# A change to a kernel

A Trainium2 kernel in Tile. Each change is traced through the code before it is run; then its result is given, and at the end why.

## The inputs

From the reference program:

~~~python
D_MODEL = 1024
BATCH = 1
SEQ = 512
DEPTH = 2
MIX_WIDTH = D_MODEL
HEAD_DIM = 64
ATTN_WIDTH = D_MODEL // 2
N_Q_HEADS = ATTN_WIDTH // HEAD_DIM
N_KV_HEADS = N_Q_HEADS // 4
KV_WIDTH = N_KV_HEADS * HEAD_DIM
WINDOW = 128
BLOCK = 128
ROPE_THETA = 500000.0
ROPE_DIM = HEAD_DIM // 4
CONV_WIDTH = D_MODEL // 4
CONV_K = 3
POOL_WIDTH = D_MODEL // 4
POOL_WINDOWS = (2, 4, 8, 16)
POOL_GROUP = POOL_WIDTH // len(POOL_WINDOWS)
IN_WIDTH = ATTN_WIDTH + 2 * KV_WIDTH + 3 * CONV_WIDTH + POOL_WIDTH
IN_SPLITS = (ATTN_WIDTH,
             ATTN_WIDTH + KV_WIDTH,
             ATTN_WIDTH + 2 * KV_WIDTH,
             ATTN_WIDTH + 2 * KV_WIDTH + CONV_WIDTH,
             ATTN_WIDTH + 2 * KV_WIDTH + 2 * CONV_WIDTH,
             ATTN_WIDTH + 2 * KV_WIDTH + 3 * CONV_WIDTH)
PEER_HEADS = 8
PEER_NKEYS = 128
PEER_EXPERTS = PEER_NKEYS * PEER_NKEYS
PEER_QDIM = 256
PEER_TOPK = 16
PEER_CHUNK = 128
EPS = 1e-6
MASK_VALUE = -1e30
_drawn_inputs = setup_inputs
def setup_inputs(seed: int = 0) -> dict:
    key = jax.random.key(seed)
    ks = jax.random.split(key, 20)
    L, D = DEPTH, D_MODEL
    def nrm(k, shape, scale):
        return jax.random.normal(k, shape, jnp.float32) * scale
    return {
        "x": nrm(ks[0], (BATCH, SEQ, D), 1.0),
        "c": nrm(ks[1], (BATCH, D), 1.0),
        "positions": jnp.arange(SEQ, dtype=jnp.int32)[None, :]
                     + jax.random.randint(ks[2], (BATCH, 1), 0, 1024, dtype=jnp.int32),
        "norm1_g": 1.0 + nrm(ks[3], (L, D), 0.02),
        "norm2_g": 1.0 + nrm(ks[4], (L, D), 0.02),
        "w_ada": nrm(ks[5], (L, D, 6 * D), 0.5 * D ** -0.5),
        "b_ada": nrm(ks[6], (L, 6 * D), 0.02),
        "w_in": nrm(ks[7], (L, D, IN_WIDTH), D ** -0.5),
        "q_norm_g": 1.0 + nrm(ks[8], (L, HEAD_DIM), 0.02),
        "k_norm_g": 1.0 + nrm(ks[9], (L, HEAD_DIM), 0.02),
        "attn_sink": nrm(ks[10], (L, N_Q_HEADS), 0.5),
        "conv_w": nrm(ks[11], (L, CONV_K, CONV_WIDTH), CONV_K ** -0.5),
        "pool_w": nrm(ks[12], (L, len(POOL_WINDOWS), POOL_GROUP, POOL_GROUP), POOL_GROUP ** -0.5),
        "pool_scale": 1.0 + nrm(ks[13], (L, POOL_WIDTH), 0.1),
        "w_out": nrm(ks[14], (L, MIX_WIDTH, D), MIX_WIDTH ** -0.5),
        "peer_wq": nrm(ks[15], (L, D, PEER_HEADS * PEER_QDIM), D ** -0.5),
        "peer_keys": nrm(ks[16], (L, 2, PEER_NKEYS, PEER_QDIM // 2), (PEER_QDIM // 2) ** -0.5),
        "peer_u": nrm(ks[17], (L, PEER_EXPERTS, D), D ** -0.5),
        "peer_v": nrm(ks[18], (L, PEER_EXPERTS, D), PEER_HEADS ** -0.5),
    }
def setup_inputs(seed=0):
    import zlib
    import numpy as np
    out = dict(_drawn_inputs(seed))
    spreads = {}
    factors = {'norm1_g': 4.555,
     'norm2_g': 37.896,
     'q_norm_g': 31.676,
     'k_norm_g': 33.056,
     'attn_sink': 8.0,
     'pool_scale': 8.0}
    for name, (base, spread) in spreads.items():
        noise = np.random.default_rng([zlib.crc32(name.encode()), seed]).standard_normal(out[name].shape)
        drawn = base * np.exp(spread * noise) if base else spread * noise
        out[name] = __import__('jax').numpy.asarray(drawn.astype(out[name].dtype))
    for name, factor in factors.items():
        out[name] = (out[name] * factor).astype(out[name].dtype)
    return out
~~~

## The kernel

This version passes the check below. Parts that the changes do not touch are left out, as marked.

~~~python
import math
from contextlib import ExitStack
import numpy as np
import concourse.bass as bass
import concourse.tile as tile
from concourse import mybir
from concourse.masks import make_identity
F32 = mybir.dt.float32
F32R = mybir.dt.float32r
F16 = mybir.dt.float16
BF16 = mybir.dt.bfloat16
I32 = mybir.dt.int32
U32 = mybir.dt.uint32
AF = mybir.ActivationFunctionType
ALU = mybir.AluOpType
AX = mybir.AxisListType
PSUM = bass.MemoryType.PSUM
DRAM = bass.MemoryType.DRAM
P = 128
D = 1024
NC = 8
S = 512
DEPTH = 2
NH = 8
NKEY = 128
TOPK = 16
NPAIR = NH * TOPK
DT = 384
NIN = 14
NCHUNK = 128
EPS = 1e-6
MASKV = -1e30
THETA = 500000.0
GSC = 16384.0
AHEAD = 44
TB = 32
IG = 4
WR = 5
POOL_WINDOWS = (2, 4, 8, 16)
C_SELA = 0
C_ROT = C_SELA + 5 * 32
C_ICNT = C_ROT + 128
C_SELB = C_ICNT + 1024
C_MIX = C_SELB + 5 * 128
C_MASK = C_MIX
C_INVF = C_MASK + 384
C_END = C_INVF + 1
# ... lines 48 to 72 left out
class Build:
    def __init__(self, ctx, tc, A, out, depth=DEPTH, dbg=None):
# ... lines 75 to 82 left out
        self.cp = ctx.enter_context(tc.tile_pool(name="cp", bufs=1))
        self.wp = ctx.enter_context(tc.tile_pool(name="wp", bufs=2))
        self.psA = ctx.enter_context(tc.tile_pool(name="psA", bufs=2, space=PSUM))
        self.dp = ctx.enter_context(tc.tile_pool(name="dramp", bufs=1, space=DRAM))
    def n(self, s):
        self.uid += 1
        return f"{s}_{self.uid}"
    def bankA(self):
        return self.psA.tile([P, 512], F32, tag="A", name=self.n("pa"))
    def bank(self, pool, tag, bufs):
        return pool.tile([P, 512], F32, tag=tag, name=self.n("pb"), bufs=bufs)
    def tap(self, key, ap):
        if key in self.dbg:
            self.nc.sync.dma_start(self.dbg[key], ap)
    def setup(self):
        nc, cp, A = self.nc, self.cp, self.A
        t = lambda shape, dt, nm: cp.tile(shape, dt, name=nm, tag=nm)
# ... lines 100 to 137 left out
        dg = self.wp.tile([P, NC, P], F32, tag="wr", name="dg", bufs=WR)
# ... lines 139 to 145 left out
    def setup2(self, tp):
        nc, cp, A = self.nc, self.cp, self.A
        t = lambda shape, dt, nm: cp.tile(shape, dt, name=nm, tag=nm)
# ... lines 149 to 151 left out
        self.trig = self.dp.tile([2, P, S], F32, name="trig", tag="trig")
        tmp = lambda nm, w=S, dt=F32: tp.tile([P, w], dt, tag=nm, name=self.n(nm), bufs=1)
# ... lines 154 to 189 left out
    def ada_load(self, l, part, c, w=None):
        if c == 0:
            self.modp[l, part] = self.cp.tile([P, NC], F32, name=f"mod{l}_{part}", tag=f"mod{l}_{part}")
        if w is None:
            w = self.wp.tile([P, D], F32, tag="wr", name=self.n("adaw"), bufs=WR)
        self.nc.sync.dma_start(w, self.A["w_ada"][l, part * NC + c])
        return w
    def ada_col(self, l, part, c, w=None, pool=False):
        nc = self.nc
        if w is None:
            w = self.ada_load(l, part, c)
        if pool:
            nc.gpsimd.tensor_tensor(w, w, self.cact, ALU.mult)
            return
        nc.vector.scalar_tensor_tensor(w, w, 1.0, self.cact, ALU.mult, ALU.mult,
                                       accum_out=self.modp[l, part][:, c:c + 1])
    def ada_fix(self, l, part, c0, c1):
        nc = self.nc
        m = self.modp[l, part][:, c0:c1]
        b = self.par["b_ada", l][:, part * NC + c0:part * NC + c1]
        nc.vector.tensor_tensor(m, m, b, ALU.add)
        if part in (1, 4):
            g = self.par["norm1" if part == 1 else "norm2", l][:, c0:c1]
            nc.vector.scalar_tensor_tensor(m, m, 1.0, g, ALU.add, ALU.mult)
    def ada(self, l, first=0):
        for part in range(first, 6):
            for c in range(NC):
                self.ada_col(l, part, c)
                if c == NC - 1:
                    self.ada_fix(l, part, 0, NC)
                    self.ready_parts.add((l, part))
                yield
    def stream_init(self, items):
        self.items = items
        self.pos = 0
        self.ready = []
        self.half = []
        self.raws = []
    def prep_raw(self):
        if self.pos < len(self.items):
            raw = self.wp.tile([P, D], F32, tag="wr", name=self.n("wr"), bufs=WR)
            self.nc.sync.dma_start(raw, self.items[self.pos])
            self.pos += 1
            self.raws.append(raw)
    def prep_hi(self, hi=None):
        if not self.raws:
            self.prep_raw()
        if not self.raws:
            return
        raw = self.raws.pop(0)
        if hi is None:
            hi = self.wp.tile([P, D], F32R, tag="wh", name=self.n("wh"), bufs=3)
        self.nc.scalar.copy(hi, raw)
        self.half.append((raw, hi))
    def prep_lo(self, eng=None, lo=None):
        if not self.half:
            return
        raw, hi = self.half.pop(0)
        if lo is None:
            lo = self.wp.tile([P, D], F32R, tag="wl", name=self.n("wl"), bufs=3)
        (eng or self.nc.vector).tensor_tensor(lo, raw, hi.bitcast(F32), ALU.subtract)
        self.ready.append((hi, lo))
    def prep(self, eng=None):
        while len(self.half) + len(self.ready) < 2 and (self.raws or self.pos < len(self.items)):
            self.prep_hi()
        if not self.ready:
            self.prep_lo(eng)
    def take(self, eng=None):
        self.prep(eng)
        return self.ready.pop(0)
    def mm(self, ps, w, hh, hl, width, cs, first, last):
        nc = self.nc
        hi, lo = w
        for c in cs:
            wh = hi[:, c * P:(c + 1) * P]
            wl = lo[:, c * P:(c + 1) * P]
            nc.tensor.matmul(ps[:, :width], wh, hh[c][:, :width], start=c == first, stop=False)
            nc.tensor.matmul(ps[:, :width], wh, hl[c][:, :width], start=False, stop=False)
            nc.tensor.matmul(ps[:, :width], wl, hh[c][:, :width], start=False, stop=c == last)
    def chunk(self, ps, hh, hl, width, eng=None):
        w = self.take(eng)
        self.prep_hi()
        self.prep_lo(eng)
        self.mm(ps, w, hh, hl, width, range(NC), 0, NC - 1)
    def chunk_multi(self, pss, hh, hl, step, eng=None, spare=None):
        n = len(pss)
        while len(self.half) + len(self.ready) < n:
            self.prep_hi()
        while len(self.ready) < n:
            self.prep_lo(eng)
        ws = [self.ready.pop(0) for _ in range(n)]
        for c in range(NC):
# ... lines 282 to 284 left out
            if c == (3 if n < 3 else 5):
                hi, lo = spare or (None, None)
                self.prep_hi(hi)
                self.prep_lo(eng, lo)
    def tables(self):
        self.nc.scalar.preload_act_table_set("natural_log_exp_and_others")
    def rsqrt(self, alloc, ms, rows, out, eps=False):
        nc = self.nc
        a, r = alloc()[:rows], out[:rows]
        t = ms
        cut = [slice(0, S // 2), slice(S // 2, S)]
        if eps:
            t = alloc()[:rows]
            nc.vector.tensor_scalar(t, ms, EPS, None, ALU.add)
        for h in cut:
            nc.scalar.activation(a[:, h], t[:, h], AF.Ln)
        for h in cut:
            nc.scalar.activation(r[:, h], a[:, h], AF.Exp, scale=-0.5)
        for h in cut:
            nc.vector.tensor_tensor(a[:, h], r[:, h], r[:, h], ALU.mult)
        for h in cut:
            nc.vector.scalar_tensor_tensor(a[:, h], a[:, h], -0.5, t[:, h], ALU.mult, ALU.mult)
        for h in cut:
            nc.vector.scalar_tensor_tensor(r[:, h], a[:, h], 1.5, r[:, h], ALU.add, ALU.mult)
        return r
    def norm_eps(self, sq):
        self.nc.vector.tensor_scalar(sq, sq, EPS * NC, None, ALU.add)
    def norm_sum(self, ms, sq, first, last):
        self.nc.tensor.matmul(ms, self.onesD, sq, start=first, stop=last)
    def warm(self, ps, n):
        for _ in range(n):
            self.nc.tensor.matmul(ps, self.iota, self.iota4.rearrange("p a b -> p (a b)"), start=True, stop=True)
    def norm_apply(self, alloc, x, l, which):
        nc, hh, hl = self.nc, self.hh, self.hl
        gs = self.modp[l, 1 if which == 1 else 4]
        sh = self.modp[l, 0 if which == 1 else 3]
        def low(c, tmp):
            nc.vector.scalar_tensor_tensor(hl[:, c], tmp, sh[:, c:c + 1], hh[:, c].bitcast(F32),
                                           ALU.add, ALU.subtract)
        prev = None
        for c in range(NC):
            tmp = alloc()
            nc.vector.scalar_tensor_tensor(tmp, x[:, c], gs[:, c:c + 1], self.rn, ALU.mult, ALU.mult)
            nc.scalar.activation(hh[:, c], tmp, AF.Identity, bias=sh[:, c:c + 1])
            if prev is not None:
                low(c - 1, prev)
                yield
            prev = tmp
        low(NC - 1, prev)
        yield
    def mixer(self, l, ada):
        nc, tc, A, x = self.nc, self.tc, self.A, self.x
        hh, hl, hc, lc = self.hh, self.hl, self.hc, self.lc
        with tc.tile_pool(name=f"mix{l}", bufs=1) as mp, \
                tc.tile_pool(name=f"mixps{l}", bufs=4, space=PSUM) as psm:
            bankB = lambda: self.bank(psm, "B", 4)
            bankC = lambda: self.bank(psm, "C", 1)
            bankE = lambda: self.bank(psm, "E", 1)
            t = lambda shape, dt, nm, **k: mp.tile(shape, dt, tag=nm, name=self.n(nm), **k)
            tmp_ = lambda: t([P, S], F32, "tmp", bufs=4)
            ch = t([P, 4, S], F32R, "ch")
            cl = t([P, 4, S], F32R, "cl")
            if l == 0:
                for z in range(4):
                    nc.sync.dma_start(x[:, 2 * z:2 * z + 2], A["x"][:, 2 * z:2 * z + 2])
            cst = t([P, C_MIX], F32, "consts")
            self.selA = cst[:, C_SELA:C_SELA + 160].rearrange("p (i m) -> p i m", i=5)
            self.rot = cst[:, C_ROT:C_ROT + 128]
            self.icnt = cst[:, C_ICNT:C_ICNT + 1024].rearrange("p (c t) -> p c t", c=2)
            self.selB = cst[0:32, C_SELB:C_SELB + 640].rearrange("p (i m) -> p i m", i=5)
            trig = t([P, 2, S], F32, "trig")
            self.trig_sb = trig
            self.sinT, self.cosT = trig[:, 0], trig[:, 1]
            qk = t([P, 5, S], F32, "qk")
            vT = t([P, S], F32, "cy", bufs=2)
            v = t([P, 4, P], F32, "v")
            qkg = t([32, 2, P], F32, "qkg")
            sinkb = t([P, NH], F32, "sinkb")
            convw = t([P, 2, 3], F32, "convw")
            psc = t([P, 2], F32, "psc")
            pw = t([P, 2, P], F32, "pw")
            nc.gpsimd.memset(pw, 0.0)
            def loads():
                ld = nc.sync
                ld.dma_start(cst, A["consts"][:, 0:C_MIX])
                if l > 0:
                    ld.dma_start(trig, self.trig.rearrange("z p t -> p z t"))
                for i, nm in enumerate(("k_norm_g", "q_norm_g")):
                    for g in range(2):
                        ld.dma_start(qkg[:, i, g * 64:(g + 1) * 64], A[nm][l].partition_broadcast(32))
                ld.dma_start(sinkb, A["attn_sink"][l].partition_broadcast(P))
                ld.dma_start(convw, A["conv_w"][l])
                ld.dma_start(psc, A["pool_scale"][l])
                for gi in range(4):
                    o = (gi % 2) * 64
                    ld.dma_start(pw[o:o + 64, gi // 2, o:o + 64], A["pool_w"][l, gi])
            pre = lambda k: None
            ap1 = self.norm_apply(tmp_, x, l, 1)
            spare = None
            if l == 0:
                flat = lambda a: a.rearrange("p a b -> p (a b)")
                prs = [flat(t([P, 4, 384], F32, "pr", bufs=3))[:, 0:D] for _ in range(3)]
                ch_, qk_ = flat(ch), flat(qk)
                slots = [qk_[:, 0:D], qk_[:, D:2 * D], *prs, flat(trig), cst[:, 0:D]]
                slot = lambda k: slots[k if k < 7 else (k - 7) % 6]
                spare = (ch_[:, 0:D], ch_[:, D:2 * D])
                loaded, used = [0], [0]
                def col_load():
                    k = loaded[0]
                    if k < 2 * NC:
                        loaded[0] += 1
                        self.ada_load(0, k % 2, k // 2, slot(k))
                def col_use():
                    k = used[0]
                    if k < 2 * NC:
                        used[0] += 1
                        self.ada_col(0, k % 2, k // 2, slot(k), k % 2 == 0)
                def fix(c):
                    w = slot(2 * c)
                    nc.scalar.activation(w, w, AF.Copy, accum_out=self.modp[0, 0][:, c:c + 1])
                    for part in range(2):
                        self.ada_fix(0, part, c, c + 1)
                    while loaded[0] < 2 * NC and loaded[0] - (7 if loaded[0] < 13 else 6) <= 2 * c + 1:
                        col_load()
                for k in range(7):
                    col_load()
                    if k in (1, 3, 5, 6):
                        self.prep_raw()
                ms = bankC()
                for c in range(0, NC, 2):
                    sq = [tmp_(), tmp_()]
                    for z in range(2):
                        nc.scalar.activation(sq[z], x[:, c + z], AF.Square)
                    nc.vector.tensor_tensor(sq[0], sq[0], sq[1], ALU.add)
                    if c == 0:
                        self.norm_eps(sq[0])
                    self.norm_sum(ms, sq[0], c == 0, c == NC - 2)
                self.tables()
                for k in range(4):
                    col_use()
                self.prep_hi()
                self.prep_lo(nc.gpsimd)
                for c in range(2):
                    fix(c)
                self.rsqrt(tmp_, ms, P, self.rn)
                for k in range(2):
                    self.prep_hi()
                    self.prep_lo(nc.gpsimd)
                for k in range(2):
                    col_use()
                next(ap1)
                for k in range(2):
                    col_use()
                def step(c):
                    nonlocal pre
                    if c + 2 < NC:
                        fix(c + 2)
                    next(ap1, None)
                    for k in range(2):
                        col_use()
                    if c == 5:
                        pre = self.setup2(mp)
                        next(pre)
                        pre = self.stepper(pre)
                        loads()
            else:
                for k in range(2):
                    self.prep_raw()
                loads()
                step = lambda c: next(ap1, None)
            bg = self.stepper(ada)
            msq = bankC()
            sqs = {}
            def qk_raw(i, ps):
                sqs[i] = tmp_()
                if i % 2:
                    nc.scalar.activation(sqs[i], ps, AF.Square)
                nc.vector.tensor_copy(qk[:, i], ps)
                if i % 2 == 0:
                    nc.scalar.activation(sqs[i], ps, AF.Square)
            def qk_ms(i):
                nc.tensor.matmul(msq[:32], self.selA[:, i], sqs[i], start=i == 0, stop=i == 4)
            n0 = 3 if l == 0 else 2
            pss = [self.bankA(), self.bankA()] + ([bankB()] if l == 0 else [])
            self.chunk_multi(pss, hc, lc, step, nc.gpsimd, spare)
            next(ap1, None)
            for i in range(n0):
                qk_raw(i, pss[i])
            self.prep_hi()
            pre(1)
            todo = list(range(n0))
            for i in range(n0, 5):
                ps = self.bankA()
                self.chunk(ps, hc, lc, S, nc.gpsimd)
                for k in todo:
                    qk_ms(k)
                todo = [i]
                qk_raw(i, ps)
                pre(2)
                bg(2)
            self.tables()
            ps = self.bankA()
            self.chunk(ps, hc, lc, S, nc.gpsimd)
            qk_ms(4)
            nc.scalar.copy(vT, ps)
            gsel = t([32, 5, P], F32, "gsel")
            nc.vector.tensor_tensor(gsel[:, 0], self.selB[:, 0], qkg[:, 0], ALU.mult)
            nc.vector.tensor_tensor(gsel[:, 1:5], self.selB[:, 1:5],
                                    qkg[:, 1:2].broadcast_to([32, 4, P]), ALU.mult)
            r = self.rsqrt(tmp_, msq[:32], 32, t([P, S], F32, "rqk"), True)
            pre(9)
            def pool_in(c):
                ps = self.bankA()
                self.chunk(ps, hc, lc, S, None if c else nc.gpsimd)
                u = t([P, S + 16], F32, "pu", bufs=2)
                nc.gpsimd.memset(u, 0.0)
                nc.scalar.copy(u[:, 8:8 + S], ps)
                s2 = t([P, S + 16], F32, "ps2", bufs=1)
                s4 = t([P, S + 16], F32, "ps4", bufs=1)
                g = nc.gpsimd
                g.tensor_tensor(s2[:, 1:528], u[:, 0:527], u[:, 1:528], ALU.add)
                g.tensor_tensor(s4[:, 2:527], s2[:, 1:526], s2[:, 3:528], ALU.add)
                dst = t([P, S], F32, "pm", bufs=2)
                if c == 0:
                    g.tensor_tensor(dst[0:64], s2[0:64, 8:520], self.icnt[0:64, 0], ALU.mult)
                    g.tensor_tensor(dst[64:128], s4[64:128, 8:520], self.icnt[64:128, 0], ALU.mult)
                else:
                    s8 = t([P, S + 16], F32, "ps2", bufs=1)
                    s16 = t([P, S + 16], F32, "ps4", bufs=1)
                    g.tensor_tensor(s8[:, 4:525], s4[:, 2:523], s4[:, 6:527], ALU.add)
                    g.tensor_tensor(s16[64:128, 8:520], s8[64:128, 4:516], s8[64:128, 12:524], ALU.add)
                    g.tensor_tensor(dst[0:64], s8[0:64, 8:520], self.icnt[0:64, 1], ALU.mult)
                    g.tensor_tensor(dst[64:128], s16[64:128, 8:520], self.icnt[64:128, 1], ALU.mult)
                g.tensor_tensor(dst, dst, u[:, 8:520], ALU.subtract)
                return dst
            def pool_out(c, dst):
                ps = bankB()
                nc.tensor.matmul(ps, pw[:, c], dst, start=True, stop=True)
                nc.scalar.activation(ch[:, 2 + c], ps, AF.Copy, scale=psc[:, c:c + 1])
                nc.vector.scalar_tensor_tensor(cl[:, 2 + c], ps, psc[:, c:c + 1], ch[:, 2 + c].bitcast(F32),
                                               ALU.mult, ALU.subtract)
            def qk_norm(i):
                b = bankB()
                nc.tensor.matmul(b, gsel[:, i], r, start=True, stop=True)
                nc.vector.tensor_tensor(qk[:, i], qk[:, i], b, ALU.mult)
            def qk_rope(i):
                b = bankB()
                nc.tensor.matmul(b, self.rot, qk[:, i], start=True, stop=True)
                tmp = tmp_()
                nc.vector.tensor_tensor(tmp, b, self.sinT, ALU.mult)
                (nc.gpsimd if i > 1 else nc.vector).tensor_tensor(qk[:, i], qk[:, i], self.cosT, ALU.mult)
                nc.vector.tensor_tensor(qk[:, i], qk[:, i], tmp, ALU.add)
            us, convs = [], []
            def conv_gate(c):
                ps = self.bankA()
                self.chunk(ps, hc, lc, S)
                cc = t([P, S + 2], F32, "cc", bufs=2)
                nc.vector.memset(cc[:, 0:1], 0.0)
                nc.vector.memset(cc[:, S + 1:S + 2], 0.0)
                nc.scalar.copy(cc[:, 1:S + 1], ps)
                us.append(cc)
            def conv_mid(c):
                ps = self.bankA()
                self.chunk(ps, hc, lc, S)
                u = us[c]
                nc.vector.tensor_tensor(u[:, 1:S + 1], ps, u[:, 1:S + 1], ALU.mult)
                y = t([P, S], F32, "cy", bufs=2)
                nc.vector.tensor_scalar(y, u[:, 1:S + 1], convw[:, c, 1:2], None, ALU.mult)
                nc.vector.scalar_tensor_tensor(y, u[:, 0:S], convw[:, c, 0:1], y, ALU.mult, ALU.add)
                nc.vector.scalar_tensor_tensor(y, u[:, 2:S + 2], convw[:, c, 2:3], y, ALU.mult, ALU.add)
                convs.append(y)
            def conv_out(c):
                ps = self.bankA()
                self.chunk(ps, hc, lc, S)
                conv_end(c, ps)
            def conv_end(c, ps):
                y = convs[c]
                nc.vector.tensor_tensor(y, y, ps, ALU.mult)
                nc.scalar.copy(ch[:, c], y)
                nc.vector.tensor_tensor(cl[:, c], y, ch[:, c].bitcast(F32), ALU.subtract)
            pm0 = pool_in(0)
            bg(2)
            b = bankB()
            for j in range(4):
                nc.tensor.transpose(b[:, j * P:(j + 1) * P], vT[:, j * P:(j + 1) * P], self.ident)
            nc.scalar.copy(v.rearrange("p a b -> p (a b)"), b)
            pm1 = pool_in(1)
            bg(2)
            qk_norm(0)
            conv_gate(0)
            bg(1)
            qk_rope(0)
            qk_norm(1)
            conv_gate(1)
            bg(1)
            pool_out(0, pm0)
            qk_rope(1)
            qk_norm(2)
            conv_mid(0)
            bg(1)
            qk_rope(2)
            qk_norm(3)
            conv_mid(1)
            bg(1)
            pool_out(1, pm1)
            qk_rope(3)
            qk_norm(4)
            conv_out(0)
            bg(1)
            qk_rope(4)
            def span(n_):
                k0, k1 = max(n_ - 1, 0), min(n_ + 2, 4)
                return k0, k1, (k1 - k0) * P
            def att_scores(n_, g):
                k0, k1, w = span(n_)
                pb = g * 64
                mx = t([P, 4], F32, "mx", bufs=3)
                sc = []
                for j in range(4):
                    b = bankB()
                    nc.tensor.matmul(b[:, :w], qk[pb:pb + 64, 1 + j, n_ * P:(n_ + 1) * P],
                                     qk[pb:pb + 64, 0, k0 * P:k1 * P], start=True, stop=False)
                    outer = [kb for kb in range(k0, k1) if kb != n_]
                    for kb in outer:
                        nc.tensor.matmul(b[:, (kb - k0) * P:(kb - k0 + 1) * P], self.identb,
                                         self.maskb[:, (kb - n_ + 1) * P:(kb - n_ + 2) * P],
                                         start=False, stop=kb == outer[-1])
                    nc.vector.tensor_reduce(mx[:, j:j + 1], b[:, :w], AX.X, ALU.max)
                    sc.append(b)
                nm = t([P, 4], F32, "nm", bufs=3)
                sk = sinkb[:, g * 4:(g + 1) * 4]
                nc.vector.scalar_tensor_tensor(nm, mx, 0.125, sk, ALU.mult, ALU.max)
                es = t([P, 4], F32, "es", bufs=3)
                nc.vector.tensor_tensor(es, sk, nm, ALU.subtract)
                nc.vector.tensor_scalar(nm, nm, -1.0, None, ALU.mult)
                sm = t([P, 4], F32, "sm", bufs=3)
                pr = t([P, 4, 384], F32, "pr", bufs=3)
                for j in range(4):
                    nc.scalar.activation(pr[:, j, :w], sc[j][:, :w], AF.Exp, bias=nm[:, j:j + 1],
                                         scale=0.125, accum_out=sm[:, j:j + 1])
                nc.scalar.activation(es, es, AF.Exp)
                return pr, sm, es
            def att_norm(n_, pr, sm, es):
                w = span(n_)[2]
                nc.vector.tensor_tensor(sm, sm, es, ALU.add)
                nc.vector.reciprocal(sm, sm)
                for j in range(4):
                    if j < 2:
                        nc.vector.tensor_scalar(pr[:, j, :w], pr[:, j, :w], sm[:, j:j + 1], None, ALU.mult)
                    else:
                        nc.scalar.activation(pr[:, j, :w], pr[:, j, :w], AF.Copy, scale=sm[:, j:j + 1])
            def att_turn(n_, g, pr):
                pts = []
                for kb in range(span(n_)[2] // P):
                    b = bankE() if kb == 1 else self.bankA()
                    for j in range(4):
                        nc.tensor.transpose(b[:, j * P:(j + 1) * P], pr[:, j, kb * P:(kb + 1) * P], self.ident)
                    pt = t([P, 512], F32, "pt", bufs=3)
                    (nc.scalar.copy if kb == 1 else nc.vector.tensor_copy)(pt, b)
                    pts.append(pt)
                return pts
            def att_out(n_, g, pts, av):
                k0, pb = span(n_)[0], g * 64
                for kb, pt in enumerate(pts):
                    nc.tensor.matmul(av[pb:pb + 64], v[:, k0 + kb, pb:pb + 64], pt,
                                     start=kb == 0, stop=kb == len(pts) - 1)
            order = [(n_, g) for n_ in range(4) for g in range(2)]
            ps1, w1 = self.bankA(), self.take()
            self.prep_hi()
            self.prep_lo()
            self.mm(ps1, w1, hc, lc, S, range(4), 0, NC - 1)
            att = {0: att_scores(*order[0])}
            self.mm(ps1, w1, hc, lc, S, range(4, 8), 0, NC - 1)
            att_norm(order[0][0], *att[0])
            att[1] = att_scores(*order[1])
            conv_end(1, ps1)
            cat_h = hc[0:4] + [ch[:, c] for c in range(4)]
            cat_l = lc[0:4] + [cl[:, c] for c in range(4)]
            av, wo, pso, late = None, [], [], None
            for idx, (n_, g) in enumerate(order):
                pts = att_turn(n_, g, att.pop(idx)[0])
                if late:
                    late()
                    late = None
                if idx < 7:
                    att_norm(order[idx + 1][0], *att[idx + 1])
                if idx < 6:
                    att[idx + 2] = att_scores(*order[idx + 2])
                else:
                    wo.append(self.take(nc.gpsimd))
                    pso.append(self.bankA() if idx == 6 else bankB())
                    self.mm(pso[-1], wo[-1], cat_h, cat_l, S, range(4, 8), 4, -1)
                if g == 0:
                    av = bankC()
                att_out(n_, g, pts, av)
                bg(1)
                if g == 1:
                    dst = hh[:, 0:4, n_ * P:(n_ + 1) * P]
                    av4 = av.rearrange("p (a b) -> p a b", a=4)
                    def late(dst=dst, av4=av4, n_=n_):
                        nc.vector.tensor_copy(dst, av4)
                        nc.vector.tensor_tensor(hl[:, 0:4, n_ * P:(n_ + 1) * P], av4, dst.bitcast(F32),
                                                ALU.subtract)
            late()
            g1 = self.modp[l, 2]
            ms = bankC()
            for c in range(NC):
                if c < 2:
                    ps = pso[c]
                    self.mm(ps, wo[c], cat_h, cat_l, S, range(4), 4, 3)
                else:
                    ps = self.bankA()
                    self.chunk(ps, cat_h, cat_l, S, nc.gpsimd)
                nc.vector.scalar_tensor_tensor(x[:, c], ps, g1[:, c:c + 1], x[:, c], ALU.mult, ALU.add)
                if c == NC - 1:
                    self.tables()
                sq = t([P, S], F32, "rqk") if c == 0 else tmp_()
                nc.scalar.activation(sq, x[:, c], AF.Square)
                if c == 0:
                    sqsum = sq
                    self.norm_eps(sq)
                elif c < NC - 1:
                    nc.gpsimd.tensor_tensor(sqsum, sqsum, sq, ALU.add)
                bg(1)
            self.norm_sum(ms, sqsum, True, False)
            self.norm_sum(ms, sq, False, True)
            self.warm(bankE(), 20)
            self.rsqrt(tmp_, ms, P, self.rn)
            while (l, 4) not in self.ready_parts:
                next(ada)
            self.tap(f"xm{l}", x)
    def peer(self, l, bg, bg2):
        nc, tc, A, x = self.nc, self.tc, self.A, self.x
        hh, hl, hc, lc = self.hh, self.hl, self.hc, self.lc
        Gd = self.dp.tile([DT // TB, P, NCHUNK, TB], F32, name=f"Gd{l}", tag="Gd")
        pss = [self.bankA(), self.bankA()]
        with tc.tile_pool(name=f"nrm{l}", bufs=1) as npool:
            alloc = lambda: npool.tile([P, S], F32, tag="tmp", name=self.n("tmp"), bufs=4)
            ap2 = self.norm_apply(alloc, x, l, 2)
            self.chunk_multi(pss, hc, lc, lambda c: next(ap2), nc.gpsimd)
            self.prep_hi()
            next(ap2, None)
        with ExitStack() as ctx:
            pp = ctx.enter_context(tc.tile_pool(name=f"peer{l}", bufs=1))
            t = lambda shape, dt, nm, **k: pp.tile(shape, dt, tag=nm, name=self.n(nm), **k)
            htok = t([P, D], F32, "htok")
            eidx = t([P, NPAIR], I32, "eidx")
            gate3 = t([P, NPAIR], F32, "gate3")
            gelu_q = []
            done = [0]
            Sd = self.dp.tile([AHEAD, P, DT], F32, name=f"Sd{l}", tag="Sd")
            def do_A(eng=None):
                i = done[0]
                done[0] += 1
                ps = self.bankA()
                self.chunk(ps, hc, lc, DT, eng)
                ga = t([P, DT], F32, "ga", bufs=4)
                nc.scalar.activation(ga, ps[:, :DT], AF.Gelu)
                if i < AHEAD:
                    nc.scalar.dma_start(Sd[i], ga)
                else:
                    gelu_q.append(ga)
            with ExitStack() as c2:
                psk = c2.enter_context(tc.tile_pool(name=f"pks{l}", bufs=6, space=PSUM))
                bankB = lambda: self.bank(psk, "B", 6)
                kp = c2.enter_context(tc.tile_pool(name=f"topk{l}", bufs=1))
                u = lambda shape, dt, nm, **k: kp.tile(shape, dt, tag=nm, name=self.n(nm), **k)
                c4 = c2.enter_context(ExitStack())
                tk = c4.enter_context(tc.tile_pool(name=f"tk{l}", bufs=1))
                tu = lambda shape, dt, nm, **k: tk.tile(shape, dt, tag=nm, name=self.n(nm), **k)
                gates = u([P, 4, NH * TOPK], F32, "ge")
                V = tu([P, 2, 4, NH, TOPK], F32, "V")
                I = tu([P, 2, 4, NH, TOPK], U32, "I")
                T = tu([P, 4, NH, TOPK], F32, "T")
                Pi = tu([P, 4, NH, TOPK], U32, "Pi")
                with ExitStack() as c3:
                    sp = c3.enter_context(tc.tile_pool(name=f"stg1_{l}", bufs=1))
                    su = lambda shape, dt, nm, **k: sp.tile(shape, dt, tag=nm, name=self.n(nm), **k)
                    keys = su([P, 2, P], F32, "keys")
                    nc.sync.dma_start(keys, A["peer_keys"][l])
                    def scores(h, hf, q):
                        b = bankB()
                        for tt in range(4):
                            nc.tensor.matmul(b[:, tt * P:(tt + 1) * P], q[:, tt * P:(tt + 1) * P], keys[:, hf],
                                             start=True, stop=True)
                        s = su([P, S], F32, "s", bufs=3)
                        nc.scalar.copy(s, b)
                        self.top16([(V[:, hf, tt, h], I[:, hf, tt, h], s[:, tt * P:(tt + 1) * P])
                                    for tt in range(4)])
                    def pairs(h):
                        self.pairs16(su, V[:, :, :, h], T[:, :, h], Pi[:, :, h],
                                     nc.gpsimd if h < NH - 1 else nc.vector)
                    def gate_exp():
                        e = gates.rearrange("p t (a b) -> p (t a) b", a=NH)
                        T4 = T.rearrange("p t a b -> p (t a) b")
                        nc.vector.tensor_tensor(e, T4, T4[:, :, 0:1].broadcast_to([P, 4 * NH, TOPK]), ALU.subtract)
                        nc.scalar.activation(e, e, AF.Exp)
                    h3 = su([P, NC, P], F32, "h3")
                    nc.vector.tensor_tensor(h3, hh[:, :, DT:].bitcast(F32), hl[:, :, DT:].bitcast(F32), ALU.add)
                    pend = None
                    for h in range(NH):
                        for hf in range(2):
                            if h == 0:
                                ps = pss[hf]
                            else:
                                ps = self.bankA()
                                self.chunk(ps, hc, lc, S, nc.gpsimd)
                            q = su([P, S], F32, "q", bufs=2)
                            nc.scalar.copy(q, ps)
                            if pend:
                                scores(*pend)
                                if hf == 1 and h > 0:
                                    pairs(h - 1)
                            pend = (h, hf, q)
                            if h == 1 and hf == 0:
                                for half in range(2):
                                    b = bankB()
                                    for j in range(4):
                                        nc.tensor.transpose(b[:, j * P:(j + 1) * P], h3[:, half * 4 + j], self.ident)
                                    nc.scalar.copy(htok[:, half * 512:(half + 1) * 512], b)
                    do_A(nc.gpsimd)
                    scores(*pend)
                    do_A(nc.gpsimd)
                    pairs(NH - 1)
                    for _ in range(2):
                        do_A(nc.gpsimd)
                    gate_exp()
                    for _ in range(2):
                        do_A(nc.gpsimd)
                If, ab = self.slots(u, tu, I, gates, Pi)
                c4.close()
                lk = c2.enter_context(tc.tile_pool(name=f"lk{l}", bufs=1))
                u = lambda shape, dt, nm, **k: lk.tile(shape, dt, tag=nm, name=self.n(nm), **k)
                ohp = c2.enter_context(tc.tile_pool(name=f"oh{l}", bufs=3))
                gst = c2.enter_context(tc.tile_pool(name=f"gst{l}", bufs=2))
                clk = [0.0, 0.0]
                def fill(dve, pe=0.0):
                    clk[0] += dve
                    clk[1] += pe
                    while clk[1] + 2.0 < clk[0] and done[0] < AHEAD - 5:
                        do_A(nc.gpsimd)
                        clk[1] += 3.95
                def operands(tt, ii, jj):
                    gate = gates[:, tt]
                    if tt == 3:
                        ef = u([P, NPAIR], F32, "ef")
                        nc.vector.tensor_scalar(ef, ii, float(NKEY), float(l * NKEY * NKEY), ALU.mult, ALU.add)
                        nc.vector.tensor_tensor(ef, ef, jj, ALU.add)
                        nc.vector.tensor_copy(eidx, ef)
                        nc.vector.tensor_copy(gate3, gate)
                        return None
                    if tt == 0:
                        self.tap(f"ii{l}", ii)
                        self.tap(f"jj{l}", jj)
                        self.tap(f"gate{l}", gate)
                    b = bankB()
                    for z, src in enumerate((ii, jj, gate)):
                        nc.tensor.transpose(b[:, z * P:(z + 1) * P], src, self.ident)
                    ij = u([P, 2, P], F16, "ij", bufs=2)
                    nc.scalar.copy(ij.rearrange("p a b -> p (a b)"), b[:, 0:256])
                    gg = u([P, 2, P], F16, "gg", bufs=2)
                    nc.scalar.activation(gg[:, 0], b[:, 256:384], AF.Copy, scale=GSC)
                    nc.vector.scalar_tensor_tensor(gg[:, 1], b[:, 256:384], GSC, gg[:, 0], ALU.mult, ALU.subtract)
                    return ij, gg
                ops = {}
                def onehots(tk_):
                    ij, gg = ops[tk_ // P]
                    o = tk_ % P
                    bc = lambda v_: v_[:, o:o + 8].rearrange("p (g t) -> p g t", t=4).unsqueeze(2) \
                        .broadcast_to([P, 2, P, 4])
                    io = self.iota4.unsqueeze(1).broadcast_to([P, 2, P, 4])
                    oh = ohp.tile([P, 3, 2, P, 4], F16, tag="oh", name=self.n("oh"))
                    oi = ohp.tile([P, 2, P, 4], F16, tag="oi", name=self.n("oi"), bufs=1)
                    nc.vector.tensor_tensor(oh[:, 0], io, bc(ij[:, 1]), ALU.is_equal)
                    nc.vector.tensor_tensor(oi, io, bc(ij[:, 0]), ALU.is_equal)
                    nc.vector.tensor_tensor(oh[:, 1], oi, bc(gg[:, 0]), ALU.mult)
                    nc.vector.tensor_tensor(oh[:, 2], oi, bc(gg[:, 1]), ALU.mult)
                    return oh
                r0 = self.lookup(u, ab, If, 0, 0)
                do_A(nc.gpsimd)
                r1 = self.lookup(u, ab, If, 0, 1)
                do_A(nc.gpsimd)
                do_A(nc.gpsimd)
                ops[0] = operands(0, r0, r1)
                do_A(nc.gpsimd)
                oh = onehots(0)
                for g8 in range(DT // 8):
                    tt, z = divmod(g8, P // 8)
                    nxt = onehots(g8 * 8 + 8) if g8 + 1 < DT // 8 else None
                    if z in (3, 7):
                        ops[tt + 1, z] = self.lookup(u, ab, If, tt + 1, z // 4)
                        fill(4.5)
                    elif z == 11:
                        ops[tt + 1] = operands(tt + 1, ops[tt + 1, 3], ops[tt + 1, 7])
                    if g8 % (TB // 8) == 0:
                        stg = gst.tile([P, NCHUNK, TB], F32, tag="stg", name=self.n("stg"))
                    for g in range(2):
                        b = bankB()
                        for k in range(4):
                            w = b[:, k * P:(k + 1) * P]
                            nc.tensor.matmul(w, oh[:, 0, g, :, k], oh[:, 1, g, :, k], start=True, stop=False)
                            nc.tensor.matmul(w, oh[:, 0, g, :, k], oh[:, 2, g, :, k], start=False, stop=True)
                        o = (g8 * 8 + g * 4) % TB
                        nc.scalar.activation(stg.rearrange("p i t -> p t i")[:, o:o + 4],
                                             b.rearrange("p (t i) -> p t i", t=4), AF.Copy, scale=1.0 / GSC)
                    fill(2.5, 0.95)
                    if (g8 + 1) % (TB // 8) == 0:
                        nc.scalar.dma_start(Gd[g8 // (TB // 8)], stg)
                    oh = nxt
            yps = ctx.enter_context(tc.tile_pool(name=f"yps{l}", bufs=6, space=PSUM))
            ys = [[self.bank(yps, "Y", 6) for _ in range(2)] for _ in range(3)]
            dn = ctx.enter_context(tc.tile_pool(name=f"dense{l}", bufs=2))
            d_ = lambda shape, dt, nm, b=2: dn.tile(shape, dt, tag=nm, name=self.n(nm), bufs=b)
# ... lines 898 to 917 left out
            def weights(ga, gt, i):
                nc.vector.tensor_tensor(ga.rearrange("p (b t) -> p b t", t=TB),
                                        ga.rearrange("p (b t) -> p b t", t=TB), gt[:, :, i % IG], ALU.mult)
                wh = d_([P, DT], F32R, "whi")
                wl = d_([P, DT], F32R, "wlo")
                nc.scalar.copy(wh, ga)
                yield
                nc.vector.tensor_tensor(wl, ga, wh.bitcast(F32), ALU.subtract)
                yield wh, wl
            def vmul(wh, wl, vh, vl, f, e):
                for tt in range(3):
                    a = wh[:, tt * P:(tt + 1) * P]
                    z = wl[:, tt * P:(tt + 1) * P]
                    y0, y1 = ys[tt]
                    nc.tensor.matmul(y0, a, vh[:, 0:512], start=f, stop=False)
                    nc.tensor.matmul(y1, a, vh[:, 512:1024], start=f, stop=False)
                    nc.tensor.matmul(y0, a, vl[:, 0:512], start=False, stop=False)
                    nc.tensor.matmul(y1, a, vl[:, 512:1024], start=False, stop=False)
                    nc.tensor.matmul(y0, z, vh[:, 0:512], start=False, stop=e)
                    nc.tensor.matmul(y1, z, vh[:, 512:1024], start=False, stop=e)
            def gather():
                KB = 8
                NB = NPAIR // KB
# ... lines 941 to 1037 left out
            if not last:
                self.tables()
                idle = self.bankA()
                self.warm(idle, 8)
# ... lines 1042 to 1045 left out
    def top16(self, jobs):
        v = self.nc.vector
        for V, I, s in jobs:
            v.max(V[:, 0:8], s)
        for V, I, s in jobs:
            v.max_index(I[:, 0:8], V[:, 0:8], s)
        for V, I, s in jobs:
            v.match_replace(s, V[:, 0:8], s, -3.0e38)
        for V, I, s in jobs:
            v.max(V[:, 8:16], s)
        for V, I, s in jobs:
            v.max_index(I[:, 8:16], V[:, 8:16], s)
# ... lines 1058 to 1073 left out
        If = u([P, 2, 4, NH, TOPK], F16, "If")
# ... lines 1075 to 1118 left out
    def run(self):
        A = self.A
# ... lines 1121 to 1135 left out
    def stepper(g):
        def bg(k):
            for _ in range(k):
                try:
                    next(g)
                except StopIteration:
                    return
        return bg
def layout(inp):
    f = lambda k: np.asarray(inp[k])
    L = DEPTH
# ... lines 1147 to 1152 left out
    def chunks(w):
        n = w.shape[-1] // P
        return np.ascontiguousarray(
            w.reshape(L, NC, P, n, P).transpose(0, 3, 2, 1, 4).reshape(L, n, P, NC * P))
# ... lines 1157 to 1181 left out
def kernel(**inputs):
# ... lines 1183 to 1186 left out
    for name, a in layout(inputs).items():
        a = np.ascontiguousarray(a)
        arrays[f"in_{name}_dram"] = a
        A[name] = nc.dram_tensor(f"in_{name}_dram", a.shape, mybir.dt.from_np(a.dtype), kind="ExternalInput").ap()
    out = nc.dram_tensor("out_0_dram", (P, NC, S), F32, kind="ExternalOutput").ap()
# ... lines 1192 to 1198 left out
~~~

## The check

Each version is built for the chip and then run in the instruction-level simulator with its race detector on. The run must end, and the outputs must be finite and agree with the reference within bounds. A version can fail by a data race, a semaphore race, a deadlock, NaN or inf, wrong values, a read of memory that it has not written, or a refusal by the build. The simulator fills memory that was never written with NaN and refuses most reads of bytes that still belong to an earlier tile. Tile gives a tile its slot at its first write; tiles of one tag take their slots in the order in which the code first writes them, while other ready work may be reordered; a deadlock over slots is found when the kernel is built.

## Change 1, to the kernel above

~~~diff
--- before.py
+++ after.py
@@ -493,6 +493,7 @@
                                     qkg[:, 1:2].broadcast_to([32, 4, P]), ALU.mult)
             r = self.rsqrt(tmp_, msq[:32], 32, t([P, S], F32, "rqk"), True)
             pre(9)
+            self.tables()
             def pool_in(c):
                 ps = self.bankA()
                 self.chunk(ps, hc, lc, S, None if c else nc.gpsimd)
@@ -691,7 +692,11 @@
             for c in range(NC):
                 if c < 2:
                     ps = pso[c]
+                    if c == 0:
+                        self.prep_lo(nc.gpsimd)
                     self.mm(ps, wo[c], cat_h, cat_l, S, range(4), 4, 3)
+                    if c == 0:
+                        self.prep_hi()
                 else:
                     ps = self.bankA()
                     self.chunk(ps, cat_h, cat_l, S, nc.gpsimd)
~~~

### Trace

1. Hunk 1 adds `self.tables()` after `pre(9)` in `mixer`: one ScalarE table preload, with no tile, tag, bank or index. Hunk 2 adds, at `c == 0` of the output projection, `self.prep_lo(nc.gpsimd)` before `self.mm(ps, wo[c], ...)` and `self.prep_hi()` after it. These touch tags `wl` (3 slots), `wh` (3), `wr` (5), and the lists `half`, `ready`, `raws`.

2. Hunk 1: could the preload leave the wrong functions active? The call loads "natural_log_exp_and_others", the set that the `self.tables()` before `rsqrt` already requests. Following ACT work is `nc.scalar.copy`, `AF.Copy` with scale, `AF.Exp` and, in the output projection, `AF.Square`. In layer 0 `pre(9)` advances `setup2`, whose body is left out and may use another set. The Trainium skill (ScalarE: Activation LUTs) says that a back-end pass puts a load before every activation that needs one, so even a reordered preload costs time only. In layer 1 `pre` is `lambda k: None`, and the preload merely repeats.

3. Hunk 2 needs the list state, written (half, ready). After `chunk_multi`, its inner `prep_hi`/`prep_lo` leaves (0,1), and the `self.prep_hi()` behind it gives (1,1). In layer 0, three are popped, the one made at c=5 goes into `spare`, giving the same (1,1).

4. A `chunk` from (1,1): `take` pops, (1,0); `prep_hi`, (2,0); `prep_lo`, (1,1). So the state is steady through the q/k, v, pool and conv chunks. `ps1, w1` does the same three calls: (1,1).

5. At idx 6 `take` finds a sum of 2 and pops: (1,0), giving `wo[0]`. At idx 7 the sum is 1, so `prep` calls `prep_hi`, (2,0), then `prep_lo`, (1,1), and pops: (1,0), giving `wo[1]`. The loop is entered at (1,0) in both versions.

6. New `prep_lo` at c=0: is `half` nonempty, and is its data written? It holds the pair made at idx 7, with `raw` loaded by DMA and `hi` written by `nc.scalar.copy(hi, raw)`. It becomes (0,1). Number the `wl` tiles: w1=k, wo[0]=k+1, wo[1]=k+2, new=k+3. With 3 slots, k+3 takes w1's slot. Its last reader is `self.mm(ps1, w1, ..., range(4, 8), ...)`, issued before the attention loop. The slot is free without any later work.

7. Operands: GpSimd `tensor_tensor` with `raw` and `hi.bitcast(F32)` in SBUF and an SBUF F32R output. No PSUM operand enters, so GpSimd's bar on PSUM does not apply, and `chunk(..., nc.gpsimd)` issues the identical form.

8. New `prep_hi`: the `wh` tiles are wo[0]=j, wo[1]=j+1, the half one=j+2, new=j+3, which reuses wo[0]'s slot. Does it overwrite weights still to be read? The last read of `wo[0]` is the `self.mm(ps, wo[c], cat_h, cat_l, S, range(4), 4, 3)` line, which stands above it at c=0. Tile therefore makes the ACT copy wait for those matmuls.

9. Can that wait close a cycle? The `mm` at c=0 needs `hc[0:4]` and `lc[0:4]`, written by `late()` on VectorE, from `av` matmuls that need `pt` copies; all of these are traced earlier. Nothing there needs ACT work behind the new copy. The ACT `Square` on `x[:, 0]` follows and also needs only those matmuls. GpSimd's new subtract precedes the `sqsum` additions and waits on nothing later.

10. `wr`, 5 slots: could an open raw be lapped? The raw from idx 7 is followed by one `bg(1)` tile, then freed by the new `prep_lo`. The new raw N is followed by at most two ada tiles (c=0, c=1), then N+1 in the c=2 chunk, before `prep_lo` reads N. N+1 is three allocations on; a lap needs five. The old code held its raw over more allocations. If `raws` were nonempty, `prep_hi` pops instead; either way FIFO order holds.

11. c=1: `wo[1]` is untouched, since j+3 used wo[0]'s slot; state is (1,1). c=2 `chunk`: pops k+3 with j+2; `prep_hi` takes j+4 in wo[1]'s slot, after its `mm` at c=1; `prep_lo` takes k+4 in wo[0]'s slot. State (1,1), exactly as the old version leaves c=2 with two `prep_hi` and two `prep_lo`. The pairing is FIFO throughout, so c=2 receives the same item, and trips c=3 to 7 and `peer` are unchanged. If items ran out, both calls return early.

12. PSUM: accumulation in `pso[0]` runs `range(4, 8)` first and `range(4)` second with flags unchanged; the new calls touch no bank. SBUF size is unchanged, as no tag or shape is new.

13. No fault was found. The riskiest access is the `prep_hi` write into `wo[0]`'s slot; it is closed by Tile's wait for the last `self.mm(ps, wo[c], ...)` of c=0. The forecast is that the version passes.

Verdict before the run: it passes the check (chance of passing: 95 in 100).

### Result

The version passed the check.

## Why change 1 passed

A near version deadlocked:

~~~text
DeadlockException: Deadlock detected!
Tile wr_386_2191 (needed by I-2192, InstDMACopy from kernel.py::231) is waiting for a slot of tag 'wr' of pool 'wp' (bufs=5); all of that tag's slots are held by wr_339_1861, wr_345_1904, wr_362_1969, wr_371_2041, wr_379_2131.
Tile wh_340_1863 (needed by I-1864, InstTensorCopy from kernel.py::242) is waiting for a slot of tag 'wh' of pool 'wp' (bufs=3); all of that tag's slots are held by wh_313_1663, wh_319_1701, wh_325_1739.
If the tiles on a line above must be live at the same time, raise bufs= for their tag or give some of them another tag.
  line 1195, in kernel: with tile.TileContext(nc) as tc:
~~~

From that version to this one:

~~~diff
--- before.py
+++ after.py
@@ -494,4 +494,5 @@
             r = self.rsqrt(tmp_, msq[:32], 32, t([P, S], F32, "rqk"), True)
             pre(9)
+            self.tables()
             def pool_in(c):
                 ps = self.bankA()
@@ -695,5 +696,6 @@
                         self.prep_lo(nc.gpsimd)
                     self.mm(ps, wo[c], cat_h, cat_l, S, range(4), 4, 3)
-                    self.prep_hi()
+                    if c == 0:
+                        self.prep_hi()
                 else:
                     ps = self.bankA()
~~~

The place most easily broken is the lookahead left for `peer`. In (half, ready), the output loop starts at (1,0). `self.prep_lo(nc.gpsimd)` makes (0,1), and the single `self.prep_hi()` under `if c == 0:` makes (1,1). Each later `chunk` returns to (1,1). In `peer`, `chunk_multi` then converts the half pair and pops two, leaving (0,0). Its own `prep_hi` at `c == 3` finds the third of three `wh` slots free.

The near version called `self.prep_hi()` at c=1 too, so every later `chunk` ended at (2,1). `chunk_multi` popped two and left (1,0): all three `wh` slots were held when its `prep_hi` asked for a fourth. The message fits: wh_313, wh_319 and wh_325 lie six apart, as output-loop trips do, and wh_340 comes later. The first two are freed only by `chunk_multi`'s last matmuls. Those need later `hh[:, c]` columns, which ScalarE writes after the waiting copy; likely that order closed the cycle, and wr_386 is backlog behind it. The message does not name the pair.

The deciding rule comes from the code and the message: with `bufs=3` a fourth `wh` tile waits until one of the three has had its last reader, and that is a deadlock when those readers need work kept behind the waiting copy on ScalarE.

On a chip. No chip run of this version is shown, and a pass in the simulator leaves that open.

The trace in hindsight. The forecast was right. Steps 5, 6, 8 and 11 decided it: the state runs (1,0), (1,1), (1,1), and c=2 ends as in the older kernel, so `peer` starts unchanged. Recounted, the slot numbers hold.

Step 9 is false in "also needs only those matmuls": `Square` reads `x[:, 0]`, which VectorE's `scalar_tensor_tensor` writes after them. The conclusion survives.

Step 11 settled `peer` by equality of state; it did not count the `wh` slots in `chunk_multi`, where the near version broke. Step 2 touched `setup2`, which is left out, and rested on the back-end pass that places table loads. The pass settles the slot doubts of steps 8 to 10 for the build.

To carry over. When a change adds a prefetch call to a rotating weight pipeline, count the tiles held at the end of the loop and carry that count into the next consumer that takes several at once, here `chunk_multi`, against the tag's `bufs`.
